# A change to a kernel

A Trainium2 kernel in raw Bass. Each change is traced through the code before it is run; then its result is given, and at the end why.

## The inputs

From the reference program:

~~~python
D_MODEL = 1024
BATCH = 1
SEQ = 256
DEPTH = 2
GRID_W = 64
CTX_LEN = 256
A_WIDTH = D_MODEL // 4
A_GROUPS = 4
A_GDIM = A_WIDTH // A_GROUPS
CHUNK = 128
B_HEAD_DIM = 64
B_HEADS = (D_MODEL // 2) // B_HEAD_DIM
B_KV_HEADS = B_HEADS // 4
B_WIDTH = B_HEADS * B_HEAD_DIM
WINDOW = 128
BLOCK = 128
C_V_DIM = 64
C_QK_DIM = C_V_DIM // 2
C_HEADS = (D_MODEL // 4) // C_V_DIM
C_WIDTH = C_HEADS * C_V_DIM
Q_BLOCK = 128
MIX_WIDTH = A_WIDTH + B_WIDTH + C_WIDTH
PROJ_SIZES = (2 * A_WIDTH, B_WIDTH, B_KV_HEADS * B_HEAD_DIM, B_KV_HEADS * B_HEAD_DIM,
              C_HEADS * 2 * C_QK_DIM, C_HEADS * 2 * C_QK_DIM, C_WIDTH)
PROJ_WIDTH = sum(PROJ_SIZES)
D_FF = 256 * ((8 * D_MODEL // 3 + 255) // 256)
CONV_W = 3
ROPE_BASE = 10000.0
EPS = 1e-6
N_MIXERS = 2
N_HEADS = 8
KV_HEADS = 2
GROUP = N_HEADS // KV_HEADS
HEAD_DIM = D_MODEL // N_HEADS
Q_DIM = N_HEADS * HEAD_DIM
KV_DIM = KV_HEADS * HEAD_DIM
AXIS_DIM = HEAD_DIM // 2
AXIS_PAIRS = AXIS_DIM // 2
D_FF_2 = 2816
def setup_inputs(seed=0):
    out = dict(first_inputs(seed))
    for name, value in second_inputs(seed + 1).items():
        if name != "x":
            out[name + "_2"] = value
    return out
def setup_inputs(seed=0):
    import zlib
    import numpy as np
    out = dict(_drawn_inputs(seed))
    spreads = {}
    factors = {'b_ada': 3.798,
     'norm1_g': 8.0,
     'norm2_g': 8.0,
     'a_bs': 8.0,
     'b_qnorm': 8.0,
     'b_knorm': 8.0,
     'b_sink': 8.0,
     'c_qnorm': 8.0,
     'c_knorm': 8.0,
     'c_lam': 8.0,
     'c_subln': 56.928,
     'conv_b': 8.0,
     'g_pre_mix_2': 3.428,
     'g_post_mix_2': 21.528,
     'g_post_ffn_2': 23.712,
     'g_q_2': 21.843,
     'g_k_2': 23.475,
     'b_pool_2': 64.0,
     'pool_scale_2': 29.264,
     'conv_b_2': 28.447,
     'b_mod_2': 3.312,
     'g_pre_ffn_2': 7.162}
    for name, (base, spread) in spreads.items():
        noise = np.random.default_rng([zlib.crc32(name.encode()), seed]).standard_normal(out[name].shape)
        drawn = base * np.exp(spread * noise) if base else spread * noise
        out[name] = __import__('jax').numpy.asarray(drawn.astype(out[name].dtype))
    for name, factor in factors.items():
        out[name] = (out[name] * factor).astype(out[name].dtype)
    return out
~~~

## The kernel

This version passes the check below. Parts that the changes do not touch are left out, as marked.

~~~python
import math
from contextlib import ExitStack
import numpy as np
import concourse.bass as bass
from concourse import mybir
F32, F32R, BF16 = mybir.dt.float32, mybir.dt.float32r, mybir.dt.bfloat16
ALU = mybir.AluOpType
ACT = mybir.ActivationFunctionType
AX = mybir.AxisListType
P = 128
D = 1024
KT = D // P
SEQ = 256
D_FF = 2816
FT = D_FF // P
EPS = 1e-6
NLAYER = 4
# ... lines 18 to 23 left out
NOUT = [8, 8, 8, 0]
NUP = 2 * FT
# ... lines 26 to 30 left out
UP0 = [OUT0[l] + NOUT[l] for l in range(NLAYER)]
DOWN0 = [UP0[l] + NUP for l in range(NLAYER)]
# ... lines 33 to 42 left out
S_QK = ["k0", "k1"] + [f"q{h}" for h in range(8)]
ROUNDS = [(0, "n1"), (0, "n2"), (1, "n1"), (1, "n2"), (2, "n1"), (2, "p1"), (2, "n2"), (2, "p2"),
# ... lines 45 to 55 stand in the diff
    return 16 * HOME[:u + 1].count(HOME[u])
def unit_before(u):
# ... lines 58 to 88 left out
    col, at = {}, 0
# ... lines 90 to 98 left out
def build(nc, A):
    ctx = ExitStack()
    with ctx:
        origin = (nc.sbuf_base + 31) // 32 * 32
        top = [origin]
        def sb(name, shape, dt=F32, at=None):
            size = 4
            for s in shape[1:]:
                size *= s
            if dt == BF16:
                size //= 2
            if at is None:
                at = top[0]
                top[0] += (size + 31) // 32 * 32
            return nc.alloc_sbuf_tensor_at(name, shape, dt, offset=at)
        X = sb("X", [P, KT, 512])
        hhat = top[0]
# ... lines 116 to 120 left out
        gwat = top[0]
# ... lines 122 to 130 left out
        MOD = sb("MOD", [P, 192, 2])
        CV = sb("CV", [P, 4 * KT + 28])
        ROW = sb("ROW", [P, 512])
        DER = sb("DER", [P, 4, KT, 2])
# ... lines 135 to 139 left out
        w0 = top[0]
# ... lines 141 to 144 left out
        GW = {"A": GWA, "B": sb("GWB", [P, 4, 512], at=w0 + 69632)}
        for s in range(4):
            GW[f"H{s}"] = sb(f"GWH{s}", [P, 4, 512], at=hhat + 8192 * s)
        for s in (0, 1, 2, 3, 4, 5, 6, 8, 9, 10):
# ... lines 149 to 157 stand in the diff
        SCQ = sb("SCQ", [P, 4, 512], F32R, at=w0 + 10240)
        SCKH = sb("SCKH", [P, 4, 512], F32R, at=w0 + 18432)
        SCKL = sb("SCKL", [P, 4, 512], F32R, at=w0 + 26624)
# ... lines 161 to 165 left out
        VV = sb("VV", [P, 4, 384], at=w0 + 51200)
        AU = sb("AU", [P, 2, 512], at=w0 + 57344)
        AV = sb("AV", [P, 4, 256], at=w0 + 61440)
# ... lines 169 to 173 left out
        SM = sb("SM", [P, 576], at=w0 + 87808)
# ... lines 175 to 177 left out
        SV = sb("SV", [P, 4, 256], at=w0 + 51200)
# ... lines 179 to 184 left out
        banks = [ctx.enter_context(nc.psum_tensor(f"B{i}", [P, 512], F32)) for i in range(8)]
        GB, MODP, STAT, RB = banks[4], banks[5], banks[6], banks[7]
        def sem(name):
            return ctx.enter_context(nc.semaphore(name))
        vec_in, cst_in, x_in, ctx2_in, lam_in = sem("vec_in"), sem("cst_in"), sem("x_in"), sem("ctx2_in"), sem("lam_in")
        tab_in = [sem(f"tab_in{l}") for l in range(NLAYER)]
        raw_ready = [sem(f"raw_ready{s}") for s in range(4)]
        hi_done, lo_done, blk_used, drained = sem("hi_done"), sem("lo_done"), sem("blk_used"), sem("drained")
# ... lines 193 to 200 stand in the diff
        lam_exp = sem("lam_exp")
        sq_ready, stat_mm, rs_ready, rr_ready, rb_ready = (sem("sq_ready"), sem("stat_mm"), sem("rs_ready"),
                                                           sem("rr_ready"), sem("rb_ready"))
        nt_ready, nh_ready, nl_ready, resid = sem("nt_ready"), sem("nh_ready"), sem("nl_ready"), sem("resid")
        affine, tap0, silu_done, prod, mid_hi, mid_lo = (sem("affine"), sem("tap0"), sem("silu_done"), sem("prod"),
                                                         sem("mid_hi"), sem("mid_lo"))
        qsq, qstat, qrs, qrr, qre, qrb, qnorm, qrot, qrope, chain = (
            sem("qsq"), sem("qstat"), sem("qrs"), sem("qrr"), sem("qre"), sem("qrb"), sem("qnorm"), sem("qrot"),
            sem("qrope"), sem("chain"))
        vn_ready, amix, amul, a_hi, bfc = sem("vn_ready"), sem("amix"), sem("amul"), sem("a_hi"), sem("bfc")
        qc_hi, qc_lo, av_rs = sem("qc_hi"), sem("qc_lo"), sem("av_rs")
        stacked = [sem(f"stacked{q}") for q in range(4)]
        sc_mm, nm_done, p_done, pd_done, pt_mm, pt_ev, pv_mm = (sem("sc_mm"), sem("nm_done"), sem("p_done"),
                                                                sem("pd_done"), sem("pt_mm"), sem("pt_ev"),
                                                                sem("pv_mm"))
        sink_in, sink_exp, group_out, c_rs, ot_ready = (sem("sink_in"), sem("sink_exp"), sem("group_out"), sem("c_rs"),
                                                        sem("ot_ready"))
        r_ready, rx_ready, rbs_mm, rbs_ev, ct_mm = (sem("r_ready"), sem("rx_ready"), sem("rbs_mm"), sem("rbs_ev"),
                                                    sem("ct_mm"))
        mt_mm, m_hi, m_lo, stored = sem("mt_mm"), sem("m_hi"), sem("m_lo"), sem("stored")
# ... lines 221 to 226 left out
        def cst(name, k=0, n=1):
            return CST[:, CCOL[name] + k:CCOL[name] + k + n]
        ident = CST[:, CCOL["ident"]:CCOL["ident"] + P]
        epsc = cst("eps")
        def mod(l, part, kt, cond=0):
            return MOD[:, 48 * l + 8 * part + kt, cond:cond + 1]
        segs = {512: 2, 256: 1}
        def wide_up(l):
            return l >= 2
# ... lines 236 to 241 left out
        def loop(eng, n, body, peel=False):
            if peel:
                body(0, False)
            with eng.Fori(1 if peel else 0, n - 1, 1) as i:
                body(i, False)
            body(n - 1, True)
# ... lines 248 to 321 left out
        TILES = [proj_tiles(l) for l in range(3)]
# ... lines 323 to 340 left out
        def mix_out(l, j, T):
            kind, k, bank = MIXES[l][j]
            if kind == "b":
                return T[:, 2:6, P * k:P * k + P], OT[:, k, 0:512].rearrange("p (a b) -> p a b", b=P)
# ... lines 345 to 351 stand in the diff
            l, which = key
            if key in ((0, "n2"), (1, "n2"), (2, "p1")):
                return [UP0[l] + 2, UP0[l] + 3]
# ... lines 355 to 366 left out
        def _(sp):
            sp.dma_start(CST[:], A["cst"]).then_inc(cst_in, 16)
            sp.dma_start(VEC[:], A["vec"]).then_inc(vec_in, 16)
            sp.dma_start(MOD[:].rearrange("p a b -> p (a b)"), A["bmod"]).then_inc(vec_in, 16)
            sp.dma_start(CV[:, 0:4 * KT], A["cvec"]).then_inc(cst_in, 16)
# ... lines 372 to 377 left out
            def stack(l, q):
                t = proj_tokens(l, L_QK[q])
                sp.wait_ge(qc_lo, 4 * l + q + 1)
                for r in range(4):
                    h, to = 2 * (q % 2) + r % 2, 32 * (r ^ 1)
# ... lines 383 to 414 left out
            for kt in range(KT):
                sp.wait_ge(resid, 8 * 3 + kt + 1)
                sp.dma_start(A["out"][:, 256 * kt:256 * kt + 256], X[:, kt, 0:256]).then_inc(stored, 16)
            sp.wait_ge(stored, 16 * KT)
        @block.gpsimd
        def _(gp):
            gp.dma_start(LP[:].rearrange("p a b c -> p (a b c)"), A["lam"]).then_inc(lam_in, 16)
            def unit(g, kt):
                u, row = unit_index(g, kt), (8 * (g - 1) + kt) * P
                if unit_before(u) is not None:
# ... lines 425 to 434 stand in the diff
                if IS_L[l]:
                    gp.dma_start(TAB[:], A["tab_l"]).then_inc(tab_in[l], 16)
                    gp.dma_start(WST[:].rearrange("p a b -> p (a b)"), A["ws"][P * l:P * l + P, :]).then_inc(
                        tab_in[l], 16)
                    gp.dma_start(BS[:].rearrange("p a b -> p (a b)"), A["bs"][P * l:P * l + P, :]).then_inc(
                        tab_in[l], 16)
                elif l == 2:
                    gp.dma_start(TAB[:, 0:640], A["tab_s"]).then_inc(tab_in[l], 16)
                else:
                    gp.dma_start(EDGE[:].rearrange("p a b c -> p (a b c)"), A["edge"]).then_inc(tab_in[l], 16)
            def spread(l, q):
# ... lines 446 to 449 left out
                gp.wait_ge(qrr, k + 1)
                if q >= 2:
                    gp.wait_ge(qrb, k - 1)
                gp.tensor_copy(RE[:, q % 2, 0:nt * P].rearrange("p (a b) -> p a b", b=P // nh),
                               SM[:, c:c + nt * nh].unsqueeze(2).broadcast_to((P, nt * nh, P // nh))
# ... lines 455 to 462 stand in the diff
                    if root is not None:
                        spread(l, root)
            def spread_sums(l):
                for qt in range(TT[l] // P):
                    k = total([4, 2], l) + qt
                    gp.wait_ge(r_ready, k + 1)
# ... lines 469 to 471 left out
            gp.wait_ge(cst_in, 32)
            gp.wait_ge(mw_ready[5], 16)
# ... lines 474 to 477 left out
            unit(3, 0)
            spread_sums(0)
# ... lines 480 to 493 stand in the diff
                gp.wait_ge(blk_used, OUT0[1] + kt)
                unit(6, kt)
            gp.wait_ge(blk_used, UP0[1] + 4)
            for kt in range(5, 8):
# ... lines 498 to 517 stand in the diff
                gp.wait_ge(blk_used, DOWN0[2] + min(4 * kt, 24))
                unit(10, kt)
            unit(11, 0)
            tables(3)
            for kt in range(1, 8):
                unit(11, kt)
        @block.scalar
        def _(act):
            act_f = nc.scalar.activation
            def hi_split(n4, s, kts):
                act.wait_ge(raw_ready[s], 16 * n4 + 16)
                if not (isinstance(n4, int) and n4 == 0):
                    act.wait_ge(blk_used, 4 * n4 - 3 + s)
                act_f(WH[s][:, 0:kts, :], RAW[s][:, 0:kts, :], ACT.Copy).then_inc(hi_done, 1)
            def ahead(n):
# ... lines 533 to 543 stand in the diff
                    act.wait_ge(gb_done, 1)
                    act.wait_ge(half_turn, 1)
                else:
                    act.wait_ge(half_mm, 1)
                act_f(ROW[:, 256 * h:256 * h + 256], GB[:, 0:256], ACT.Copy).then_inc(gb_ev if h else half_ev, 1)
# ... lines 549 to 554 left out
            def late_squares(key, c):
                l, which = key
                r = ROUND[key]
                act.wait_ge(resid, 8 * (POST[l - 1, "p2"] if which == "n1" else POST[l, "p1"]) + 2 * c + 2)
# ... lines 559 to 561 left out
            def pool_out(g):
                done = stats_done(ROUND[3, "p1"]) - 8
                act.wait_ge(blk_used, BASE[3] + g + 1)
# ... lines 565 to 572 left out
            def roots(key):
# ... lines 574 to 579 left out
                act_f(RS[:, 0:nt], STAT[:, 0:nt], ACT.Sqrt, scale=1.0 / D, bias=epsc).then_inc(rs_ready, 1)
            def norm_hi(key):
                l, which = key
# ... lines 583 to 592 stand in the diff
                        row_half(1)
                    act.wait_ge(nt_ready, base + kt + 1)
# ... lines 595 to 631 left out
            def proj(l):
# ... lines 633 to 635 left out
                for i in range(NSLOT[l]):
# ... lines 637 to 646 left out
                    if i < TPROJ[l] - IS_L[l]:
                        T = TILES[l][i]
# ... lines 649 to 663 left out
                        else:
                            to = {"bv": VV, "av0": AV, "v0": SV}[name]
# ... lines 666 to 678 left out
                            warm(ACT.Exp)
# ... lines 680 to 687 stand in the diff
                            src = ident if k == 0 else TAB[:, LT[f"mask{k - 1}"]:LT[f"mask{k - 1}"] + P]
# ... lines 689 to 756 left out
            def attention(l):
                its = ITEMS[l]
                ub, ib = total(NUNIT, l), total(NITEM, l)
                def exps(it):
# ... lines 761 to 764 left out
                    act_f(PB[:, u % 4, :], SBANK[u % 3][:], ACT.Exp, bias=SM[:, 320 + u:321 + u], scale=-1.0,
                          accum_out=SM[:, 384 + u:385 + u]).then_inc(p_done, 1)
# ... lines 767 to 794 left out
            def w_up(l):
                t = TT[l]
                def body(i, last):
                    for j in range(2):
                        s0 = 2 * j
                        pair = 2 * i + j
                        pg = pairs_base(l) + pair
                        n4 = UP0[l] // 4 + i
                        yg, yv = Y[:, 2 * j, 0:t], Y[:, 2 * j + 1, 0:t]
                        g_w = (lambda k: VEC[:, bass.ds(VCOL[l, "cw"] + (NUP if IS_L[l] else FT) * k + pair, 1)]) \
                            if not isinstance(i, int) else (lambda k: vec(l, "cw", (NUP if IS_L[l] else FT) * k + pair))
                        cbg = vec(l, "cb", pair) if isinstance(i, int) else VEC[:, bass.ds(VCOL[l, "cb"] + pair, 1)]
                        act.wait_ge(mid_lo, pg + 1)
                        act.wait_ge(blk_used, 4 * n4 + s0 + 1)
                        if wide_up(l):
                            act_f(Y[:, s0, 256:512], banks[s0][:, 256:512], ACT.Copy).then_inc(apart, 1)
                            split(n4, s0, last)
                            act.wait_ge(drained, TUP0[l] + 4 * i + s0 + 1)
                        act_f(yg, Y[:, s0, 256:512] if wide_up(l) else banks[s0][:, 0:t], ACT.Identity, scale=g_w(1),
                              bias=cbg).then_inc(affine, 1)
                        if wide_up(l):
                            act.wait_ge(blk_used, 4 * n4 + s0 + 2)
                            act_f(Y[:, s0 + 1, 256:512], banks[s0 + 1][:, 256:512], ACT.Copy).then_inc(apart, 1)
                        else:
                            split(n4, s0, last)
                        if wide_up(l):
                            act.wait_ge(tapped, FT * (l - 2) + pair + 1)
                        else:
                            act.wait_ge(drained, TUP0[l] + 4 * i + s0 + 1)
                        act_f(yg, yg, ACT.Silu).then_inc(silu_done, 1)
                        act.wait_ge(blk_used, 4 * n4 + s0 + 2)
                        if IS_L[l]:
                            v_w = vec(l, "cw", NUP + FT + pair) if isinstance(i, int) else \
                                VEC[:, bass.ds(VCOL[l, "cw"] + NUP + FT + pair, 1)]
                            cbv = vec(l, "cb", FT + pair) if isinstance(i, int) else \
                                VEC[:, bass.ds(VCOL[l, "cb"] + FT + pair, 1)]
                            act_f(yv, banks[s0 + 1][:, 0:t], ACT.Identity, scale=v_w, bias=cbv).then_inc(affine, 1)
                        split(n4, s0 + 1, last)
                        act.wait_ge(prod, pg + 1)
                        mid = MIDH[t][:, pair, :] if isinstance(i, int) else MIDH[t][:, bass.ds(pair, 1), :]
                        act_f(mid, yv if isinstance(i, int) else Y[:, 2 * j + 1:2 * j + 2, 0:t], ACT.Copy).then_inc(
                            mid_hi, 1)
# ... lines 837 to 842 stand in the diff
                    if last:
                        warm(ACT.Sqrt)
                    for a in range(2):
                        for s in range(4):
                            n4 = DOWN0[l] // 4 + 2 * i + a
                            act.wait_ge(blk_used, 4 * n4 + s + 1)
                            if s == 3 and not IS_L[l]:
                                src = banks[a][:, 0:256]
                                if wide_tile(l, 2 * i + a):
                                    act.wait_ge(drained, TDOWN0[l] + 2 * i + a + 1)
                                    src = Y[:, a, 256:512]
                                tile_squares(l, "down", 2 * i + a, a, src)
                                yb = YB[:, 2 * i + a, :] if isinstance(i, int) else YB[:, bass.ds(2 * i + a, 1), :]
                                if not isinstance(i, int):
                                    src = src.unsqueeze(1)
                                gate = DER[:, 3, 2 * i + a, 0:1] if isinstance(i, int) else \
                                    DER[:, 3, bass.ds(2 * i + a, 1), 0:1].rearrange("p a b -> p (a b)")
                                act_f(yb, src, ACT.Copy, scale=gate).then_inc(
                                    yb_done if wide_tile(l, 2 * i + a) else drained, 1)
                            if last and a == 1:
                                if s < 2:
                                    ahead(DOWN0[l] + 4 * (2 * i + a) + s)
                            else:
# ... lines 866 to 873 stand in the diff
            act_f(CV[:, 0:4 * KT], CV[:, 0:4 * KT], ACT.Silu).then_inc(cv_ready, 1)
# ... lines 875 to 882 left out
            for l in range(NLAYER):
# ... lines 884 to 891 left out
                else:
                    act.wait_ge(gw_used, unit_index(10, 3) + 1)
# ... lines 894 to 913 left out
        def _(dve):
            v = nc.vector
            links = [0]
            def link(ins):
                ins.then_inc(chain, 1)
                links[0] += 1
                dve.wait_ge(chain, links[0])
# ... lines 921 to 924 left out
            def ahead(n):
# ... lines 926 to 937 stand in the diff
                for part in range(2):
                    m = MOD[:, 8 * part + 4 * h:8 * part + 4 * h + 4, :].rearrange("p (b q) c -> p b q c", q=2)
                    ins = v.tensor_tensor(m, m, t[:, part, :, :, 0:2], ALU.add)
                ins.then_inc(mod_add if h else half_add, 1)
                dve.wait_ge(mod_add if h else half_add, 1)
# ... lines 943 to 961 left out
            def norm(key):
# ... lines 963 to 977 left out
                if which[0] == "p":
# ... lines 979 to 992 left out
                    def add_back(c):
                        dve.wait_ge(post_t, base // 2 + c + 1)
                        x = X[:, 2 * c:2 * c + 2, 0:256]
                        v.tensor_tensor(x, x, NORM[256][:, 2 * (c % 2):2 * (c % 2) + 2, :], ALU.add).then_inc(resid, 2)
# ... lines 997 to 1004 left out
                slot, part = (0, 0) if which == "n1" else (1, 3)
# ... lines 1006 to 1013 stand in the diff
                                                     scalar=mod(l, part, kt, s), in1=HH[:, kt, cols].bitcast(F32),
                                                     op0=ALU.add, op1=ALU.subtract)
# ... lines 1016 to 1037 left out
            def proj(l):
# ... lines 1039 to 1071 left out
                for i in range(NSLOT[l]):
# ... lines 1073 to 1098 left out
                    if IS_L[l] and i - QS[l] in (10, 11):
                        gated(i - QS[l] - 10)
# ... lines 1101 to 1108 stand in the diff
                def minima(s):
                    nk, at, h = s["keys"][1] - s["keys"][0], s["at"], s["h"]
# ... lines 1111 to 1118 left out
                    if s["kind"] == "b":
# ... lines 1120 to 1122 left out
                        if s["last"]:
                            dve.wait_ge(nm_done, ub + s["u"] + 2)
                            g = s["qt"]
                            v.tensor_tensor(SM[:, 8 * g:8 * g + 8], SM[:, 314 + at:322 + at], vec(l, "sink", 0, 8),
                                            ALU.add).then_inc(sink_in, 1)
# ... lines 1128 to 1273 left out
            def w_up(l):
# ... lines 1275 to 1278 left out
                def body(i, last):
                    for j in range(2):
                        s0 = 2 * j
                        pair = 2 * i + j
# ... lines 1283 to 1332 left out
                        else:
                            dve.wait_ge(silu_done, pg + 1)
                            dve.wait_ge(blk_used, 4 * n4 + s0 + 2)
# ... lines 1336 to 1341 stand in the diff
                                            ALU.subtract).then_inc(mid_lo, 1)
                        else:
# ... lines 1344 to 1361 stand in the diff
                        for s in range(4):
                            n4 = DOWN0[l] // 4 + 2 * i + a
                            if s == 3 and IS_L[l]:
                                dve.wait_ge(blk_used, 4 * n4 + s + 1)
                                residual(l, 5, 2 * i + a, banks[a])
                            elif s == 3 and wide_tile(l, 2 * i + a):
                                dve.wait_ge(blk_used, 4 * n4 + s + 1)
                                if not (isinstance(i, int) and i == 0):
                                    dve.wait_ge(yb_done, (KT - 1) * (l - 2) + 2 * i + a - 1)
                                v.tensor_reduce(Y[:, a, 256:512], banks[a][:].rearrange("p (a b) -> p b a", a=2), AX.X,
                                                ALU.add).then_inc(drained, 1)
                            if last and a == 1:
                                if s < 2:
                                    ahead(DOWN0[l] + 4 * (2 * i + a) + s)
                            else:
                                lo_split(n4 + 1, s, DOWN_KT[s])
# ... lines 1378 to 1388 stand in the diff
                else:
                    loop(dve, KT // 2, body, peel=True)
# ... lines 1391 to 1483 left out
        def _(pe):
            mm = nc.tensor.matmul
# ... lines 1486 to 1541 left out
            def first_blocks():
# ... lines 1543 to 1559 left out
                for k in range(4, 8):
                    for b in (0, 1):
                        ins = part(b, [k], (nl_ready, 0))
                        if k == 7:
                            ins.then_inc(blk_used, 1)
            def mod_unit(g, kt):
# ... lines 1566 to 1587 stand in the diff
            def acc_sum(r, t):
                pe.wait_ge(acc_done, 7 * EARLY[r] + 7)
# ... lines 1590 to 1604 left out
            def norm_sums(key):
# ... lines 1606 to 1613 left out
                if key in FILL_ROOT:
                    fill(*FILL_ROOT[key])
# ... lines 1616 to 1626 stand in the diff
                base = norm_count[ROUND[l, "n1"]]
                col, _, _ = scols[l]
# ... lines 1629 to 1666 left out
                for i in range(NSLOT[l]):
                    if (2 if l == 0 else 0) <= i < TPROJ[l] - IS_L[l]:
                        T = TILES[l][i]
                        n, bank = BASE[l] + T["b"], tile_bank(l, i)
                        pe.wait_ge(lo_done, n + T["blocks"])
# ... lines 1672 to 1675 left out
                        if T["qs"] is None:
                            ins = products(n % 4, 8, bank, proj_tokens(l, T["name"]),
                                           ready=(nl_ready, base) if i == 0 else None)
                        else:
                            ins = products_tok(n % 4, T["blocks"], bank, T["qs"])
                        if T["last"]:
                            ins.then_inc(blk_used, T["blocks"])
# ... lines 1683 to 1685 left out
                    if root is not None:
                        sums(root)
# ... lines 1688 to 1699 stand in the diff
                        gated_mix(i - QS[l] - 10)
                if l == 0:
                    mod_turn(2)
# ... lines 1703 to 1708 left out
            def weave(l):
# ... lines 1710 to 1765 left out
                def last_tile():
                    T = TILES[l][-1]
# ... lines 1768 to 1789 left out
                for j in range(len(S) + 3):
# ... lines 1791 to 1797 stand in the diff
                        scores(S[j])
# ... lines 1799 to 1819 left out
            def attention(l):
# ... lines 1821 to 1831 left out
                def values(it):
# ... lines 1833 to 1837 left out
                    for k in range(4):
                        ins = mm(OBANK[it["grp"] % 2][:, c:c + P], PTS[:, i % 2, P * k:P * k + P], it["val"](k),
                                 start=k == 0, stop=k == 3)
                    ins.then_inc(pv_mm, 1)
# ... lines 1842 to 1848 stand in the diff
                        ins = nc.tensor.transpose(banks[5][:, P * k:P * k + P], SOT[:, qt, c + P * k:c + P * k + P], ident)
# ... lines 1850 to 1869 left out
            def w_out(l):
# ... lines 1871 to 1875 left out
                for m in range(8):
# ... lines 1877 to 1880 left out
                    products(n % 4, 8, banks[OUT_BANKS[l][m % 4]], TT[l], first=m >= len(begun),
                             ks=begun[m] if m < len(begun) else None).then_inc(blk_used, 1)
# ... lines 1883 to 1889 stand in the diff
                def body(i, last):
                    n4 = UP0[l] // 4 + i
                    for s in range(4):
                        pe.wait_ge(lo_done, 4 * n4 + s + 1)
                        pe.wait_ge(drained, TUP0[l] + 4 * i + s - 3)
                        if wide_up(l):
                            ins = products_apart(s, 8, banks[s], ready=(nl_ready, nbase) if s == 0 else None)
                        else:
                            ins = products(s, 8, banks[s], t, ready=(nl_ready, nbase) if s == 0 else None)
# ... lines 1899 to 1906 stand in the diff
                    for a in range(2):
                        n4 = DOWN0[l] // 4 + 2 * i + a
                        pe.wait_ge(drained, TDOWN0[l] + 2 * i + a - 1)
                        for s in range(4):
                            pe.wait_ge(lo_done, 4 * n4 + s + 1)
                            k0 = sum(DOWN_KT[:s])
                            ready = (mid_lo, 2 + FT * l + k0) if isinstance(i, int) and i == 0 and a == 0 else None
                            if wide_tile(l, 2 * i + a):
                                ins = products_apart(s, DOWN_KT[s], banks[a], k0=k0, T=MID[t], first=s == 0,
                                                     stop=s == 3, ready=ready)
                            else:
# ... lines 1918 to 1931 stand in the diff
                if l:
                    norm_sums((l, "n1"))
# ... lines 1934 to 1937 left out
                else:
                    base = norm_count[ROUND[3, "n1"]]
                    for b in range(4):
# ... lines 1941 to 1947 left out
                        ins.then_inc(blk_used, 1)
# ... lines 1949 to 1972 left out
def _rope(d):
    n = d // 4
    inv = (np.float32(10000.0) ** (-np.arange(n, dtype=np.float32) / np.float32(n))).astype(np.float32)
    row = np.repeat(np.arange(SEQ // 64, dtype=np.float32), 64)
# ... lines 1977 to 1992 left out
def _layout(i):
# ... lines 1994 to 2002 left out
    bm = np.stack([i["b_ada"][0], i["b_ada"][1], i["b_mod_2"][0], i["b_mod_2"][1]]).reshape(4 * 48, P).T
    t["bmod"] = f(np.repeat(bm[:, :, None], 2, axis=2).reshape(P, -1))
# ... lines 2005 to 2010 stand in the diff
        if name[:2] == "bq":
            return [at["bq"] + c for c in pair[P * int(name[2]):P * int(name[2]) + P]]
# ... lines 2013 to 2076 left out
~~~

## The check

Each version is built for the chip and then run in the instruction-level simulator with its race detector on. The run must end, and the outputs must be finite and agree with the reference within bounds. A version can fail by a data race, a semaphore race, a deadlock, NaN or inf, wrong values, a read of memory that it has not written, or a refusal by the build. The simulator fills memory that was never written with NaN and refuses most reads of bytes that still belong to an earlier tile.

## Change 1, to the kernel above

~~~diff
--- before.py
+++ after.py
@@ -45,11 +45,12 @@
           (3, "n1"), (3, "p1"), (3, "n2"), (3, "p2")]
 ROUND = {k: i for i, k in enumerate(ROUNDS)}
 HOMES = {1: "A B A B A B A B", 2: "A B A B A B A B", 3: "A R0 R1 R2 R3 R4 R5 R6", 6: "A R6 R8 R9 R10 R6 A R8",
-         7: "H0 H1 H2 H3 R6 A R8 A", 8: "A K0 K1 R5 R6 R8 R9 R10", 9: "A K0 K1 R6 R8 R9 R10 A",
-         10: "H0 H1 H2 H3 R6 A R8 R9", 11: "R10 R6 A R8 R9 R10 R6 A"}
+         9: "A K0 K1 R5 R6 R8 R9 R10", 10: "H0 H1 H2 H3 R6 A R8 R9", 11: "R10 R6 A R8 R9 R10 R6 A"}
 PE_GROUPS = list(HOMES)
 HOME = [h for g in PE_GROUPS for h in HOMES[g].split()]
-WEIGHED = [4, 5]
+DOTS = [7, 8, 4, 5]
+def turn_place(g):
+    return ([0] + PE_GROUPS).index(g)
 def unit_index(g, kt):
     return 8 * PE_GROUPS.index(g) + kt
 def unit_count(u):
@@ -149,9 +150,11 @@
             GW[f"R{s}"] = sb(f"GWR{s}", [P, 4, 512], at=w0 + 8192 * s)
         for s in range(2):
             GW[f"K{s}"] = sb(f"GWK{s}", [P, 4, 512], at=w0 + 20480 + 8192 * s)
-        WACC = {4: sb("WACC4", [P, 8, 256], at=hhat), 5: sb("WACC5", [P, 8, 256], at=hhat + 16384)}
-        WINV = [sb(f"WINV{b}", [P, 4, 256], at=at) for b, at in enumerate(
-            (hhat + 8192, hhat + 12288, hhat + 24576, hhat + 28672, gwat, gwat + 4096))]
+        CB = [sb(f"CB{k}", [P, D], at=gwat + 4096 * k) for k in range(2)]
+        WDOT = [[sb(f"WDU{b}", [P, D], at=at) for b, at in enumerate(
+            [w0 + 32768 + 4096 * b for b in range(3)] + [w0 + 77824 + 4096 * b for b in range(3)])],
+            [sb(f"WDD{b}", [P, D], at=hhat + 4096 * b) for b in range(6)]]
+        DOT = DER[:, 2].rearrange("p a b -> p (a b)")
         LP = sb("LP", [P, 2, 4, 32], at=w0 + 65536)
         LPM = sb("LPM", [P, 2, 2, 32], at=w0 + 65536 + 1024)
         QKB = sb("QKB", [P, 5, 512], at=w0)
@@ -193,8 +196,8 @@
         mw_ready = [sem(f"mw_ready{c}") for c in range(6)]
         half_mm, half_ev, half_turn, half_add = sem("half_mm"), sem("half_ev"), sem("half_turn"), sem("half_add")
         gw_ready = {k: sem(f"gw_ready_{k}") for k in GW}
-        winv_ready = [sem(f"winv_ready{b}") for b in range(6)]
-        weighed_v, wsum_mm = sem("weighed_v"), sem("wsum_mm")
+        wdot_ready = [sem(f"wdot_ready{b}") for b in range(6)]
+        cb_in, cb_silu, dotted = sem("cb_in"), sem("cb_silu"), sem("dotted")
         gw_used, gb_done, gb_ev, sel_done, mod_add = (sem("gw_used"), sem("gb_done"), sem("gb_ev"), sem("sel_done"),
                                                       sem("mod_add"))
         cv_ready, lam_ready, lam_dots = sem("cv_ready"), sem("lam_ready"), sem("lam_dots")
@@ -345,7 +348,7 @@
             return T[:, 6:8, 256 * k:256 * k + 256], bank[:].rearrange("p (a t) -> p a t", a=2)
         OUT_BANKS = [[2, 3, 0, 1], [2, 3, 0, 1], [0, 1, 2, 3]]
         norm_count = [8 * sum(w[0] == "n" for _, w in ROUNDS[:r]) for r in range(len(ROUNDS))]
-        TURNED = {(2, "n2"): 8, (3, "n1"): 10, (3, "n2"): 11}
+        TURNED = {(2, "n2"): 9, (3, "n1"): 10, (3, "n2"): 11}
         LATE = [k for k in ROUNDS if k == (3, "p1") or not IS_L[k[0]] and k[1] == "n2" or k == (3, "n1")]
         EARLY = {ROUND[k]: n for n, k in enumerate([k for k in ROUNDS if k not in LATE])}
         def after_norm(key):
@@ -425,10 +428,11 @@
                     gp.wait_ge(gw_used, unit_before(u) + 1)
                 gp.dma_start(GW[HOME[u]][:].rearrange("p a b -> p (a b)"), A["wmod1"][row:row + P, :]
                              ).then_inc(gw_ready[HOME[u]], 16)
-            def fetch(g, n, to, ready):
-                row = (8 * (g - 1) + n // 2) * P
-                gp.dma_start(to.rearrange("p a b -> p (a b)"),
-                             A["wmod1"][row:row + P, 1024 * (n % 2):1024 * (n % 2) + 1024]).then_inc(ready, 16)
+            def fetch(n):
+                if n >= 6:
+                    gp.wait_ge(dotted, n - 5)
+                gp.dma_start(WDOT[n // 32][n % 32 % 6][:], A["wdot"][P * n:P * n + P, :]).then_inc(
+                    wdot_ready[n % 32 % 6], 16)
             def tables(l):
                 if l:
                     gp.wait_ge(blk_used, BASE[l])
@@ -455,8 +459,6 @@
                                ).then_inc(qre, 1)
             def proj(l):
                 for i in range(NSLOT[l]):
-                    if l == 2 and i == 3:
-                        unit(7, 7)
                     if l == 0 and 1 <= i < 15:
                         unit(1 + (i + 1) // 8, (i + 1) % 8)
                     root, _ = lagged(l, i)
@@ -480,14 +482,17 @@
             for kt in range(1, 8):
                 gp.wait_ge(blk_used, OUT0[0] + kt)
                 unit(3, kt)
+            gp.wait_ge(gw_used, unit_index(3, 0) + 1)
+            for k in range(2):
+                gp.dma_start(CB[k][:], A["cbc"][P * k:P * k + P, :]).then_inc(cb_in, 16)
+            gp.wait_ge(gw_used, unit_index(3, 7) + 1)
+            for n in range(32):
+                fetch(n)
             gp.wait_ge(blk_used, DOWN0[0])
-            for n in range(32):
-                if n >= 6:
-                    gp.wait_ge(weighed_v, n - 5)
-                fetch(4 + n // 16, n % 16, WINV[n % 6][:], winv_ready[n % 6])
+            for n in range(32, 64):
+                fetch(n)
             tables(1)
             proj(1)
-            gp.wait_ge(weighed_v, 32)
             unit(6, 0)
             spread_sums(1)
             for kt in range(1, 5):
@@ -498,20 +503,12 @@
                 unit(6, kt)
             gp.dma_start(X[:, :, 256:512], A["ctx2"].rearrange("p (k t) -> p k t", k=KT)).then_inc(ctx2_in, 16)
             gp.wait_ge(blk_used, DOWN0[1])
-            for kt in range(7):
-                gp.wait_ge(blk_used, DOWN0[1] + 4 * kt)
-                unit(7, kt)
             tables(2)
             proj(2)
             for kt in range(3):
-                unit(8, kt)
+                unit(9, kt)
             for kt in range(3, 8):
                 gp.wait_ge(blk_used, OUT0[2] + kt - 2)
-                unit(8, kt)
-            for kt in range(4):
-                unit(9, kt)
-            gp.wait_ge(blk_used, UP0[2] + 4)
-            for kt in range(4, 8):
                 unit(9, kt)
             gp.wait_ge(blk_used, DOWN0[2])
             for kt in range(8):
@@ -533,11 +530,8 @@
                 if n + 4 < BASE[NLAYER]:
                     hi_split((n + 4) // 4, (n + 4) % 4, block_kts(n + 4))
             def row_out(g):
-                if g in WEIGHED:
-                    act.wait_ge(wsum_mm, g - 3)
-                else:
-                    act.wait_ge(gw_used, unit_index(g, 7) + 1)
-                act.wait_ge(sel_done, g)
+                act.wait_ge(gw_used, unit_index(g, 7) + 1)
+                act.wait_ge(sel_done, turn_place(g))
                 act_f(ROW[:], GB[:], ACT.Copy).then_inc(gb_ev, 1)
             def row_half(h):
                 if h:
@@ -583,10 +577,6 @@
                 t = TN[l] if which == "n1" else TT[l]
                 part = 0 if which == "n1" else 3
                 base = norm_count[ROUND[key]]
-                if key == (1, "n1"):
-                    row_out(4)
-                elif key == (2, "n1"):
-                    act.wait_ge(gw_used, unit_index(7, 3) + 1)
                 for kt in range(KT):
                     if key == (0, "n1") and kt == 4:
                         hi_split(0, 1, 8)
@@ -680,8 +670,8 @@
                     if i < TPROJ[l] - 1 and TILES[l][i]["last"]:
                         for b in range(TILES[l][i]["blocks"]):
                             ahead(BASE[l] + TILES[l][i]["b"] + b)
-                    if (l, i) in ((0, 8), (0, 16), (1, 5), (2, 8)):
-                        row_out({(0, 8): 1, (0, 16): 2, (1, 5): 5, (2, 8): 7}[l, i])
+                    if (l, i) in ((0, 8), (0, 16)):
+                        row_out({(0, 8): 1, (0, 16): 2}[l, i])
                     if IS_L[l] and i == 5:
                         act.wait_ge(tab_in[l], 48)
                         for k in range(3):
@@ -837,6 +827,10 @@
                 def split(n4, s, last):
                     hi_split(n4 + 1, s, DOWN_KT[s] if last else 8)
                 warm(ACT.Silu)
+                if l == 0:
+                    act.wait_ge(cb_in, 32)
+                    for k in range(2):
+                        act_f(CB[k][:], CB[k][:], ACT.Silu).then_inc(cb_silu, 1)
                 loop(act, FT // 2, body)
             def w_down(l):
                 def body(i, last):
@@ -866,8 +860,8 @@
                                 hi_split(n4 + 1, s, DOWN_KT[s])
                             if s == 3 and IS_L[l]:
                                 tile_squares(l, "down", 2 * i + a, a, banks[a])
-                            if l in (1, 2) and isinstance(i, int) and i == 0 and a == 0 and s == 0:
-                                row_out(6 if l == 1 else 9)
+                            if l == 1 and isinstance(i, int) and i == 0 and a == 0 and s == 0:
+                                row_out(6)
                 loop(act, KT // 2, body, peel=True)
             act.wait_ge(cst_in, 32)
             act.wait_ge(cv_ready, 1)
@@ -926,12 +920,12 @@
                 if n + 4 < BASE[NLAYER]:
                     lo_split((n + 4) // 4, (n + 4) % 4, block_kts(n + 4))
             def mod_apply(g, second):
-                dve.wait_ge(sel_done, g + 1)
+                dve.wait_ge(sel_done, turn_place(g) + 1)
                 m = (MOD[:, 16 * g:16 * g + 16, :] if isinstance(g, int) else MOD[:, bass.ds(16 * g, 16), :]).rearrange(
                     "p (j i) c -> p j i c", j=4)
                 t = MODP[:].rearrange("p (i j r) -> p j i r", i=4, j=4)[:, :, :, 2 * second:2 * second + 2]
                 v.tensor_tensor(m, m, t, ALU.add).then_inc(mod_add, 1)
-                dve.wait_ge(mod_add, g + 1)
+                dve.wait_ge(mod_add, turn_place(g) + 1)
             def mod_half(h):
                 dve.wait_ge(sel_done if h else half_turn, 1)
                 t = MODP[:, 0:256].rearrange("p (q a b r) -> p a b q r", q=2, a=2, b=2)
@@ -1006,8 +1000,6 @@
                 base = norm_count[r]
                 def lo(kt):
                     dve.wait_ge(nh_ready, base + kt + 1)
-                    if key == (1, "n1") and kt == 0:
-                        dve.wait_ge(wsum_mm, 2)
                     for s in range(segs[t]):
                         cols = slice(256 * s, 256 * s + 256)
                         ins = v.scalar_tensor_tensor(out=HL[:, kt, cols], in0=NORM[t][:, kt % 4, cols],
@@ -1101,8 +1093,8 @@
                     if i < TPROJ[l] - 1 and TILES[l][i]["last"]:
                         for b in range(TILES[l][i]["blocks"]):
                             ahead(BASE[l] + TILES[l][i]["b"] + b)
-                    if (l, i) in ((0, 11), (1, 4), (1, 9), (2, 11)):
-                        mod_apply({(0, 11): 1, (1, 4): 4, (1, 9): 5, (2, 11): 7}[l, i], l // 2)
+                    if (l, i) == (0, 11):
+                        mod_apply(1, 0)
             def weave(l):
                 S, nq = SLOTS[l], TT[l] // P
                 ub, ib, gbs = total(NUNIT, l), total(NITEM, l), total(NGROUP, l)
@@ -1336,6 +1328,9 @@
                             v.tensor_tensor(yv, banks[s0 + 1][:, 0:t], yg, ALU.mult).then_inc(drained, 1)
                         if not wide_up(l):
                             lo_split(n4 + 1, s0 + 1, DOWN_KT[s0 + 1] if last else 8)
+                        if l == 0 and pair < 16:
+                            dot(2 * pair)
+                            dot(2 * pair + 1)
                         dve.wait_ge(mid_hi, pg + 1)
                         if isinstance(i, int):
                             v.tensor_tensor(MIDL[t][:, pair, :], yv, MIDH[t][:, pair, :].bitcast(F32),
@@ -1344,18 +1339,22 @@
                             v.tensor_tensor(MIDL[t][:, bass.ds(pair, 1), :], Y[:, 2 * j + 1:2 * j + 2, 0:t],
                                             MIDH[t][:, bass.ds(pair, 1), :].bitcast(F32),
                                             ALU.subtract).then_inc(mid_lo, 1)
-                loop(dve, FT // 2, body, peel=wide_up(l))
-            def weigh(n):
-                g, h = 4 + n // 16, n % 2
-                c = CV[:, 4 * (n % 16 // 2):4 * (n % 16 // 2) + 1]
-                acc = WACC[g][:, 4 * h:4 * h + 4, :]
-                dve.wait_ge(winv_ready[n % 6], 16 * (n // 6 + 1))
-                if n % 16 < 2:
-                    v.tensor_scalar(acc, WINV[n % 6][:], c, None, ALU.mult).then_inc(weighed_v, 1)
+                if l == 0:
+                    dve.wait_ge(cb_silu, 2)
+                    for i in range(FT // 2):
+                        body(i, i == FT // 2 - 1)
                 else:
-                    dve.wait_ge(weighed_v, n - 1)
-                    v.scalar_tensor_tensor(out=acc, in0=WINV[n % 6][:], scalar=c, in1=acc, op0=ALU.mult,
-                                           op1=ALU.add).then_inc(weighed_v, 1)
+                    loop(dve, FT // 2, body, peel=wide_up(l))
+            def dot(n):
+                g, k, t = DOTS[n // 16], n % 16, WDOT[n // 32][n % 32 % 6]
+                dve.wait_ge(wdot_ready[n % 32 % 6], 16 * (n // 32 * (6 if n % 32 % 6 < 2 else 5) + n % 32 // 6 + 1))
+                ins = v.scalar_tensor_tensor(out=t[:], in0=t[:], scalar=1.0, in1=CB[n // 32][:], op0=ALU.mult,
+                                             op1=ALU.mult, accum_out=DOT[:, k:k + 1])
+                ins.then_inc(dotted, 1)
+                if k == 15:
+                    dve.wait_ge(dotted, n + 1)
+                    m = MOD[:, 16 * g:16 * g + 16, 0]
+                    link(v.tensor_tensor(m, m, DOT, ALU.add))
             def w_down(l):
                 def body(i, last):
                     for a in range(2):
@@ -1378,11 +1377,11 @@
                             if l == 0:
                                 for n in range(5 * (2 * i + a - 1) + (0, 1, 2, 4)[s], 5 * (2 * i + a - 1) + (1, 2, 4, 5)[s]):
                                     if 0 <= n < 32:
-                                        weigh(n)
+                                        dot(32 + n)
                             if s == 0 and not (isinstance(i, int) and i == 0):
                                 accumulate(l, "down", 2 * i + a - 1, 1 - a)
-                            if l < 3 and a == 1 and s == 0 and isinstance(i, int) and i == 0:
-                                mod_apply((3, 6, 9)[l], int(l > 0))
+                            if l < 2 and a == 1 and s == 0 and isinstance(i, int) and i == 0:
+                                mod_apply((3, 6)[l], l)
                 if l == 0:
                     for i in range(KT // 2):
                         body(i, i == KT // 2 - 1)
@@ -1566,22 +1565,15 @@
                 u = unit_index(g, kt)
                 pe.wait_ge(gw_ready[HOME[u]], unit_count(u))
                 if kt == 0:
-                    pe.wait_ge(gb_ev, g)
+                    pe.wait_ge(gb_ev, turn_place(g))
                 mod_kt(kt, GW[HOME[u]]).then_inc(gw_used, 1)
-            def weighed_sum(g):
-                pe.wait_ge(weighed_v, 16 * (g - 3))
-                pe.wait_ge(gb_ev, g)
-                for j in range(4):
-                    ins = mm(GB[32 * j:32 * j + 32, :].rearrange("p (a b) -> p a b", b=256), cst("pick", 31, 32),
-                             WACC[g][:, 2 * j:2 * j + 2, :], start=True, stop=True)
-                ins.then_inc(wsum_mm, 1)
             def fill(g, kts):
                 for kt in kts:
                     mod_unit(g, kt)
             def mod_turn(g):
-                pe.wait_ge(gb_ev, g + 1)
+                pe.wait_ge(gb_ev, turn_place(g) + 1)
                 if g:
-                    pe.wait_ge(mod_add, g)
+                    pe.wait_ge(mod_add, turn_place(g))
                 for q in range(4):
                     ins = nc.tensor.transpose(MODP[:, P * q:P * q + P], ROW[:, P * q:P * q + P], ident)
                 ins.then_inc(sel_done, 1)
@@ -1616,11 +1608,9 @@
                 norm_spread(r, nt)
                 if key in FILL_SPREAD:
                     fill(*FILL_SPREAD[key])
-                if key == (1, "n1"):
-                    weighed_sum(5)
-            FILL_ROOT = {(0, "n2"): (3, [4]), (1, "n2"): (6, [0]), (2, "n1"): (7, [2]), (2, "p1"): (8, [2]), (2, "p2"): (10, [2])}
-            FILL_SPREAD = {(0, "n2"): (3, [5, 6, 7]), (1, "n2"): (6, [1, 2, 3, 4]), (2, "n2"): (9, [0, 1, 2, 3]), (2, "n1"): (7, [3, 4]), (2, "p1"): (8, [3, 4, 5, 6, 7]),
-                           (2, "p2"): (10, [3, 4, 5, 6, 7]), (3, "n1"): (11, [0, 1, 2, 3]),
+            FILL_ROOT = {(0, "n2"): (3, [4]), (1, "n2"): (6, [0]), (2, "p1"): (9, [2]), (2, "p2"): (10, [0])}
+            FILL_SPREAD = {(0, "n2"): (3, [5, 6, 7]), (1, "n2"): (6, [1, 2, 3, 4]), (2, "p1"): (9, [3, 4, 5, 6, 7]),
+                           (2, "p2"): (10, [1, 2, 3, 4, 5]), (3, "n1"): (11, [0, 1, 2, 3]),
                            (3, "p1"): (11, [4, 5, 6, 7])}
             def proj(l):
                 names = qk_names[l]
@@ -1688,12 +1678,10 @@
                         if root == 0:
                             pe.wait_ge(tab_in[l], 48 if IS_L[l] else 16)
                         rotate(root)
-                    if (l, i) in ((0, 10), (1, 3), (1, 8), (2, 10)):
-                        mod_turn({(0, 10): 1, (1, 3): 4, (1, 8): 5, (2, 10): 7}[l, i])
+                    if (l, i) == (0, 10):
+                        mod_turn(1)
                     if l == 0 and 1 <= i < 17:
                         mod_unit(1 + (i - 1) // 8, (i - 1) % 8)
-                    if l == 2 and i in (2, 4, 7):
-                        mod_unit(7, {2: 5, 4: 6, 7: 7}[i])
                     if spr is not None:
                         spread(spr)
                     if IS_L[l] and i - QS[l] in (10, 11):
@@ -1791,7 +1779,7 @@
                     if j == 1:
                         pe.wait_ge(qnorm, qb + 9)
                         pe.wait_ge(bfc, l + 1)
-                        pe.wait_ge(mod_add, (3, 6)[l])
+                        pe.wait_ge(mod_add, turn_place(2 + l) + 1)
                     if j == 2:
                         last_tile()
                     if j < len(S):
@@ -1842,7 +1830,7 @@
                 def mix(j):
                     qt, c, n, m = mix_groups(l)[j]
                     pe.wait_ge(group_out, gbs + j + 1)
-                    pe.wait_ge(mod_add, 8)
+                    pe.wait_ge(mod_add, turn_place(6) + 1)
                     if j:
                         pe.wait_ge(m_lo, mt_base[l] + j)
                     for k in range(n):
@@ -1883,7 +1871,7 @@
                     if l == 0 and m in (2, 5):
                         fill(3, [m // 3])
                 if l != 1:
-                    fill(3 if l == 0 else 8, [2, 3] if l == 0 else [0, 1])
+                    fill(3 if l == 0 else 9, [2, 3] if l == 0 else [0, 1])
                 acc_sum(r, t)
             def w_up(l):
                 t = TT[l]
@@ -1899,8 +1887,8 @@
                         ins.then_inc(blk_used, 1)
                 nbase = norm_count[ROUND[l, "n2"]]
                 loop(pe, FT // 2, body)
-                if l in (1, 2):
-                    fill(*((6, [5, 6, 7]) if l == 1 else (9, [4, 5, 6, 7])))
+                if l == 1:
+                    fill(6, [5, 6, 7])
             def w_down(l):
                 t = TT[l]
                 def body(i, last):
@@ -1918,14 +1906,10 @@
                                 ins = products(s, DOWN_KT[s], banks[a], t, k0=k0, H=MIDH[t], L=MIDL[t], first=s == 0,
                                                stop=s == 3, ready=ready)
                             ins.then_inc(blk_used, 1)
-                            if l < 3 and isinstance(i, int) and i == 0 and a == 0 and s == 2:
-                                mod_turn((3, 6, 9)[l])
+                            if l < 2 and isinstance(i, int) and i == 0 and a == 0 and s == 2:
+                                mod_turn((3, 6)[l])
                 r, tn = norm_after(l, "down")
                 loop(pe, KT // 2, body, peel=True)
-                if l == 0:
-                    weighed_sum(4)
-                elif l < 3:
-                    fill((7, 10)[l - 1], [0, 1])
                 acc_sum(r, tn)
             first_blocks()
             for l in range(NLAYER):
@@ -2005,6 +1989,8 @@
     m = [_mod_groups(w) for w in (i["w_ada"][0], i["w_ada"][1], i["w_mod_2"][0], i["w_mod_2"][1])]
     t["wmod0"] = f(m[0][0].reshape(2, 4, P, 2, 2, 512).transpose(4, 0, 2, 1, 3, 5).reshape(4 * P, 4096))
     t["wmod1"] = f(np.concatenate([m[0][1:], m[1], m[2], m[3]]).reshape(88 * P, 2048))
+    t["wdot"] = f(np.concatenate([m[g // 3][g % 3].reshape(D, 2048).T for g in DOTS]))
+    t["cbc"] = f(np.concatenate([np.broadcast_to(i[k][0], (P, D)) for k in ("c_2", "c")]))
     at = {"au": 0, "av": 256, "bq": 512, "bk": 1024, "bv": 1152, "cq": 1280, "ck": 1536, "cv": 1792}
     pair = [h * 64 + d for q in range(4) for h in (q, q + 4) for d in range(64)]
     def cols_of(name):
~~~

### Trace

1. Hunks in order.
 - Tables: `HOMES` loses groups 7 and 8, group 9 takes 8's old homes, and `DOTS`/`turn_place` arrive.
 - SBUF: `WACC`/`WINV` become `CB` (gwat), `WDOT` (w0+32768.., w0+77824.., hhat..) and `DOT` (in DER).
 - Semaphores: `wdot_ready`, `cb_in`, `cb_silu`, `dotted`.
 - `TURNED[(2,"n2")]` becomes 9.
 - gpsimd: new `fetch`, CB loads, 64 fetches; units 7 and 8 go.
 - scalar: `row_out` counts by `turn_place`; row_out of 4, 5, 7 and the w_down 9 go; Silu on CB.
 - vector: `mod_apply` counts; `dot` in w_up(0) and w_down(0); w_up(0) is unrolled.
 - tensor: `weighed_sum` goes; `FILL_ROOT`, `FILL_SPREAD`, `w_out`, `w_up` and `w_down` fills are redealt; `mod_add` waits change.
 - Layout: `wdot`, `cbc`.

2. Counts by `turn_place`. The list `[0] + PE_GROUPS` is 0,1,2,3,6,9,10,11, so the places are 0..7. `mod_add` reaches 3 after group 2, 4 after group 3, 5 after group 6. weave waits `turn_place(2 + l) + 1`, which is 3 for l=0 and 4 for l=1. `mix` waits `turn_place(6) + 1` = 5. Each is the number of turns applied by then, so the renumbering is consistent.

3. Does `dot` wait for the right bytes? For n=0..31, buffers 0 and 1 are filled six times and 2..5 five times. n=0 waits `wdot_ready[0]` 16; n=31 is buffer 1, wait 16*(5+1)=96. n=32 is buffer 0 of the second set, wait 16*(6+0+1)=112. n=63 is buffer 1, wait 16*(6+5+1)=192. `fetch(38)` reuses WDD0 after `dotted` 33, which is dot 32. The counts agree.

4. Are the WDU bytes overwritten in layer 0's w_up? The 12288 bytes from w0+32768 overlie R4 and R5. The fetches follow `gp.wait_ge(gw_used, unit_index(3, 7) + 1)`, so those reads are over. Where the MID tiles lie is left out. Dots occupy pairs 0..15 only, and dot 31 has k=15, hence `dve.wait_ge(dotted, n + 1)` = 32. DVE therefore cannot proceed to a later pair's product before all 32 dots have completed. A reuse from pair 16 on is ordered by that wait.

5. CB sits on GWA's bytes. Its load follows `gw_used` past unit (3,0), the last earlier user of A in group 3. The ACT Silu waits `cb_in` 32, and DVE waits `cb_silu` 2. Can `unit(6, 0)`, also home A, overwrite CB[1] now that `gp.wait_ge(weighed_v, 32)` is gone? gpsimd first runs `proj(1)`, whose `spread` waits `qrr` for layer 1. DVE gets there only after dot 63's `dotted` 64 wait in w_down(0). That chain orders it.

6. The second fetch set writes hhat. It starts after `blk_used, DOWN0[0]`, so the up products have finished reading the normed tiles. No later printed line before layer 1 writes there. Closed on the printed lines.

7. Values. For a turned group, strip j and quarter q of GB land in MOD column 4j+q, i.e. weight column 128*(4j+q)+p. `wdot` row 128*k+p goes to `DOT[:, k:k+1]`, the same place. Groups 7 and 8 take `CB[0]` = c_2; 4 and 5 take `CB[1]` = c. DOT is reused at n=16 only after `link` has waited out the add. That accum_out sums is taken as the builder's behaviour.

8. Now PE's use of each group's eight units, since `row_out(g)` demands `gw_used` of `unit_index(g, 7) + 1`.
 - Group 3: w_out gives 0, 1 and 2, 3; root [4]; spread [5, 6, 7]. Eight.
 - Group 6: [0], [1..4], w_up [5, 6, 7]. Eight.
 - Group 9: `fill(... 9, ... [0, 1])`, root [2], spread [3..7]. Eight.
 - Group 11: [0..3] and [4..7]. Eight.

9. Group 10. Before, w_down's `fill((7, 10)[l - 1], [0, 1])` with l=2, root [2] and spread [3..7] made eight. After, the w_down fill is removed, and what remains is `(2, "p2"): (10, [0])` in `FILL_ROOT` and `(10, [1, 2, 3, 4, 5])` in `FILL_SPREAD`. That is units 0..5, six. Could an unprinted line issue units 6 and 7? The unchanged lines stood beside eight printed units in the passing version, and every `mod_unit` adds one to `gw_used`. A further pair there would have made ten and shifted every later count. So the hidden lines do not issue them.

10. Follow the numbers. `PE_GROUPS.index(10)` is 5, so `unit_index(10, 0)` is 40. When the (2,"p2") fills end, `gw_used` is 40+6 = 46. The visible ACT wait `unit_index(10, 3) + 1` = 44 is met. `row_out(10)`, belonging to `TURNED[(3, "n1")]`, waits `gw_used` ≥ `unit_index(10, 7) + 1` = 48.

11. Can later PE work raise 46 to 48? The next units are group 11's, `(3, "n1"): (11, [0, 1, 2, 3])`. `mod_unit(11, 0)` has kt=0, hence `pe.wait_ge(gb_ev, turn_place(11))` = 7. `gb_ev` counts row copies: groups 0,1,2,3,6,9 give 6, and the seventh is `row_out(10)` itself. `mod_turn(10)` waits `gb_ev` ≥ `turn_place(10) + 1` = 7 as well. Whichever comes first, PE stands at `gb_ev` 7 with `gw_used` at 46, while ACT stands at `gw_used` 48 before it can raise `gb_ev` to 7. Neither queue passes its wait.

12. gpsimd does not break it: it only loads units, and `unit(11, 3)` on R8, last used by (10,6), itself waits `gw_used` 47. DVE's `mod_apply(10, ...)` waits `sel_done` 7, which follows the same turn. The Trainium skill, on debugging hangs, lists an unsatisfiable set of semaphore waits as a usual cause of a kernel hang, which is this picture.

13. Weighing. The DOT machinery, CB reuse and renumbered waits close on printed lines; the accum_out semantics and a few left-out placements are minor risks. The missing units 6 and 7 of group 10 are certain on every schedule and stop PE and ACT against each other at the start of layer 3. The forecast is a deadlock.

Verdict before the run: it deadlocks (chance of passing: 4 in 100).

### Result

The version deadlocked.

~~~text
DeadlockException: Deadlock detected!
simulate(): machine quiescent with 9 timeline(s) still parked — deadlock:
  Core 0: PE waits for ACT, ACT waits for PE.
  The program has branches, so an instruction said to be still to come may never run.
  Core 0: PE is stuck at I-13355 (EventSemaphore, just before kernel.py:1578): gb_ev (Sem156) is 6 and must be >= 7. ACT I-3629 (Activation, kernel.py:535) would add 1, but comes 1 instruction after I-3628, where ACT is stuck; 1 more instruction would add to it.
  Core 0: ACT is stuck at I-3628 (EventSemaphore, just before kernel.py:535): gw_used (Sem154) is 46 and must be >= 48. PE I-13374 (Matmult, kernel.py:1522) would add 1, but comes 15 instructions after I-13355, where PE is stuck; 7 more instructions would add to it.
  Core 0: SP is stuck at I-14147 (FusedRegOps, just before kernel.py:380): lo_done (Sem114) is 300 and must be >= 301. DVE I-7007 (TensorTensor, kernel.py:917) would add 1, but comes 44 instructions after I-6933, where DVE is stuck; 35 more instructions would add to it.
  Core 0: DVE is stuck at I-6933 (TensorTensor, kernel.py:927): sel_done (Sem157) is 6 and must be >= 7. PE I-13359 (Matmult, kernel.py:1578) would add 1, but comes 4 instructions after I-13355, where PE is stuck; 1 more instruction would add to it.
  Core 0: PL is stuck at I-1133 (DMACopy, kernel.py:429): gw_used (
~~~

## Trying a fix

Steps 9 to 11 found it: PE waits `gb_ev` 7 at 6 (Sem156), ACT waits `gw_used` 48 at 46 (Sem154). The "7 more" PE increments match group 11 alone. Units 6 and 7 of group 10 belong before its turn; the (2, "p2") spread already holds its neighbours.

~~~diff
--- before.py
+++ after.py
@@ -1611,5 +1611,5 @@
             FILL_ROOT = {(0, "n2"): (3, [4]), (1, "n2"): (6, [0]), (2, "p1"): (9, [2]), (2, "p2"): (10, [0])}
             FILL_SPREAD = {(0, "n2"): (3, [5, 6, 7]), (1, "n2"): (6, [1, 2, 3, 4]), (2, "p1"): (9, [3, 4, 5, 6, 7]),
-                           (2, "p2"): (10, [1, 2, 3, 4, 5]), (3, "n1"): (11, [0, 1, 2, 3]),
+                           (2, "p2"): (10, [1, 2, 3, 4, 5, 6, 7]), (3, "n1"): (11, [0, 1, 2, 3]),
                            (3, "p1"): (11, [4, 5, 6, 7])}
             def proj(l):
~~~

The two added units bring `gw_used` from 46 to 48 before PE waits for `gb_ev` 7, so ACT can copy the row. Their loads on R8 and R9 are already issued by gpsimd after `DOWN0[2] + 24` and need nothing later from PE. Groups 3, 6, 9 and 11 have eight units each. The remaining risk is layer 3 and the output values, which the deadlock hid, the dot sums included. Chance of passing: 88 in 100.

The patched version passed the check.

The patched version passed, so the hang is gone in the simulator, and the layer 3 code and output values that it hid met the check; the version was not run on a chip. The patch cures the fault: it restores two missing units of work, without a changed wait. The dot sums, the new `HOMES` and the new waits stay. Group 10 still has no unit ahead of `acc_sum` in `w_down`; `fill(10, [0, 1])` there, with the later lists starting at 2, would be another place.

## Why change 1 failed

`row_out` has `act.wait_ge(gw_used, unit_index(g, 7) + 1)`, so every group whose row it copies must have all eight of its units used first. Before the change, `fill((7, 10)[l - 1], [0, 1])` in `w_down` served groups 7 and 10 alike and gave group 10 its first two units. The change deleted that call along with group 7, and its new lists did not make up the number.

The rule comes from the code's own counts. Such waits would hang a chip too: the Trainium skill on debugging hangs names unsatisfiable semaphore waits as a usual cause.

The trace in hindsight. Steps 9 to 11 decided it, and they hold. Steps 9 and 10 leaned on unprinted lines for the absence of hidden fills and for the `row_out(10)` call; the message settles both, since the count is what the printed fills give and ACT is stuck just before kernel.py:535, the copy in `row_out`. Step 12's stop of DVE at `mod_apply(10, ...)` holds too, and its figure for gpsimd, `gw_used` 47, agrees with the homes. Step 4 left the MID placement open and looked at only three of the six `WDU` buffers: the other three, from `w0 + 77824`, overlie part of R9, all of R10 and `SM`. Step 7 assumed what `accum_out` does. The patched version keeps the whole `dot` machinery and the renumbered waits and passes, which settles these points for the check.

To carry over. When a change redeals units of work among fill sites, add up the units issued for each group and compare with the count its consumer waits for, here `unit_index(g, 7) + 1`, especially when one fill call served two groups and is deleted although only one of them is gone.
